# A change to a kernel

A Trainium2 kernel in raw Bass. Each change is traced through the code before it is run; then its result is given, and at the end why.

## The inputs

From the reference program:

~~~python
D_MODEL = 1024
BATCH = 1
SEQ = 2048
DEPTH = 1
DEC_BATCH = 1
DEC_SEQ = 32
PAST_LEN = 1024
CHUNK = 64
D_MIX = D_MODEL
ML_HEADS = 4
ML_DIM = 128
ML_WIDTH = ML_HEADS * ML_DIM
SB_HEADS = 8
SB_DIM = 64
SB_WIDTH = SB_HEADS * SB_DIM
Q_BLOCK = 128
D_FF = 2816
CONV_W = 3
EPS = 1e-6
SPLIT_SIZES = (ML_WIDTH, ML_WIDTH, ML_WIDTH, ML_WIDTH, ML_HEADS, ML_HEADS, SB_WIDTH, SB_WIDTH, SB_WIDTH)
D_IN = 4 * ML_WIDTH + 2 * ML_HEADS + 3 * SB_WIDTH
kernel_name = "hymba_mlstm_stickbreaking_convffn_step"
_drawn_inputs = setup_inputs
def setup_inputs(seed: int = 0) -> dict:
    key = jax.random.key(seed)
    ks = jax.random.split(key, 32)
    nrm = lambda k, shape: jax.random.normal(k, shape, jnp.float32)
    return {
        "x_prompt": nrm(ks[0], (BATCH, SEQ, D_MODEL)),
        "x_sample": nrm(ks[1], (DEC_BATCH, DEC_SEQ, D_MODEL)),
        "c_prompt": nrm(ks[2], (BATCH, D_MODEL)),
        "c_sample": nrm(ks[3], (DEC_BATCH, D_MODEL)),
        "state_mlstm_c": 0.1 * nrm(ks[4], (DEPTH, DEC_BATCH, ML_HEADS, ML_DIM, ML_DIM)),
        "state_mlstm_n": 0.5 * nrm(ks[5], (DEPTH, DEC_BATCH, ML_HEADS, ML_DIM)),
        "state_mlstm_m": 0.5 * nrm(ks[6], (DEPTH, DEC_BATCH, ML_HEADS)),
        "cache_sb_k": nrm(ks[7], (DEPTH, DEC_BATCH, PAST_LEN, SB_HEADS, SB_DIM)),
        "cache_sb_v": nrm(ks[8], (DEPTH, DEC_BATCH, PAST_LEN, SB_HEADS, SB_DIM)),
        "state_ffn_conv": nrm(ks[9], (DEPTH, DEC_BATCH, CONV_W - 1, 2 * D_FF)),
        "w_ada": 0.5 * D_MODEL ** -0.5 * nrm(ks[10], (DEPTH, D_MODEL, 6 * D_MODEL)),
        "b_ada": 0.01 * nrm(ks[11], (DEPTH, 6 * D_MODEL)),
        "norm1_w": 1.0 + 0.02 * nrm(ks[12], (DEPTH, D_MODEL)),
        "w_in": D_MODEL ** -0.5 * nrm(ks[13], (DEPTH, D_MODEL, D_IN)),
        "b_ig": 0.1 * nrm(ks[14], (DEPTH, ML_HEADS)),
        "b_fg": 3.0 + 0.5 * nrm(ks[15], (DEPTH, ML_HEADS)),
        "ml_norm_w": 1.0 + 0.02 * nrm(ks[16], (DEPTH, ML_HEADS, ML_DIM)),
        "sb_q_norm_w": 1.0 + 0.02 * nrm(ks[17], (DEPTH, SB_DIM)),
        "sb_k_norm_w": 1.0 + 0.02 * nrm(ks[18], (DEPTH, SB_DIM)),
        "sb_out_norm_w": 1.0 + 0.02 * nrm(ks[19], (DEPTH, SB_WIDTH)),
        "w_out": D_MIX ** -0.5 * nrm(ks[20], (DEPTH, D_MIX, D_MODEL)),
        "norm2_w": 1.0 + 0.02 * nrm(ks[21], (DEPTH, D_MODEL)),
        "w_up": D_MODEL ** -0.5 * nrm(ks[22], (DEPTH, D_MODEL, 2 * D_FF)),
        "w_conv": CONV_W ** -0.5 * nrm(ks[23], (DEPTH, CONV_W, 2 * D_FF)),
        "b_conv": 0.01 * nrm(ks[24], (DEPTH, 2 * D_FF)),
        "w_down": D_FF ** -0.5 * nrm(ks[25], (DEPTH, D_FF, D_MODEL)),
    }
def setup_inputs(seed=0):
    import zlib
    import numpy as np
    out = dict(_drawn_inputs(seed))
    spreads = {}
    factors = {'cache_sb_k': 4.362,
     'b_fg': 2.693,
     'ml_norm_w': 8.0,
     'sb_q_norm_w': 8.0,
     'sb_k_norm_w': 2.823,
     'sb_out_norm_w': 8.0,
     'norm2_w': 2.784,
     'b_conv': 8.0}
    for name, (base, spread) in spreads.items():
        noise = np.random.default_rng([zlib.crc32(name.encode()), seed]).standard_normal(out[name].shape)
        drawn = base * np.exp(spread * noise) if base else spread * noise
        out[name] = __import__('jax').numpy.asarray(drawn.astype(out[name].dtype))
    for name, factor in factors.items():
        out[name] = (out[name] * factor).astype(out[name].dtype)
    return out
~~~

## The kernel

This version passes the check below. Parts that the changes do not touch are left out, as marked.

~~~python
from contextlib import ExitStack
import numpy as np
import concourse.bass as bass
from concourse import mybir
F32 = mybir.dt.float32
F32R = mybir.dt.float32r
ACT = mybir.ActivationFunctionType
ALU = mybir.AluOpType
AX = mybir.AxisListType
P = 128
D = 1024
KD = D // P
SEQ, DEC, PAST = 2048, 32, 1024
NPT = SEQ // P
NT = NPT + 1
TOK = NT * P
MH, MD = 4, 128
SH, SD = 8, 64
W5 = 512
# ... lines 20 to 22 left out
FAR = -1e30
NPB = PAST // P
NMOD = 2 * KD
# ... lines 26 to 32 left out
def at_least(eng, sem, value):
    if not (isinstance(value, int) and value <= 0):
        eng.wait_ge(sem, value)
def tok(t):
    return bass.ds(t * P, P)
class Kernel:
# ... lines 39 to 41 left out
    def sem(self, name):
        self.nsem += 1
        self.own.append(self.nc.alloc_semaphore(f"{name}_{self.nsem}"))
        return self.own[-1]
# ... lines 46 to 49 left out
    def sems(self, *names):
        return [self.sem(n) for n in names]
    def scratch(self, name, shape, dt=F32):
        self.d[name] = self.nc.dram_tensor(name, shape, dt, kind="Internal").ap()
        return self.d[name]
def sbuf(nc, ctx, name, shape, dt=F32):
    return ctx.enter_context(nc.sbuf_tensor(name, shape, dt))
def psum(nc, ctx, name, shape):
    return ctx.enter_context(nc.psum_tensor(name, shape, F32))
def modulation(k, c):
    nc, d = k.nc, k.d
    loaded, bias_in, zero, sig_ready, silu_ready, mod_psum, rows_ready, mod_turned, mod_ready, scale1, lead = k.sems(
# ... lines 62 to 64 left out
    w_in = [k.sem(f"w_ada_loaded{n}") for n in range(NCH)]
    with ExitStack() as s:
        wa = sbuf(nc, s, "w_ada_sb", [P, NCH, KD, W5])
        cT = sbuf(nc, s, "cT", [P, KD, 2])
        sg = sbuf(nc, s, "sg", [P, KD, 2])
        sc, n2 = c["silu_c"], c["norm2"]
# ... lines 71 to 76 stand in the diff
        @block.sync
        def _(sp):
            sp.dma_start(cT[:], d["c_T"]).then_inc(loaded, 16)
            src = d["w_ada"].rearrange("(k p) n -> p k n", p=P)
            for n in range(NCH):
                sp.dma_start(wa[:, n], src[:, :, n * W5:(n + 1) * W5]).then_inc(w_in[n], 16)
# ... lines 83 to 91 stand in the diff
            nc.gpsimd.memset(c["fold"][:], 0.0).then_inc(zero, 1)
            nc.gpsimd.memset(c["one"][:], 1.0).then_inc(zero, 1)
            pool.wait_ge(zero, 9)
# ... lines 95 to 105 stand in the diff
            for n in range(2):
                pool.wait_ge(zero, 14 + n)
# ... lines 108 to 115 stand in the diff
            act.dma_start(bias[:], d["b_ada"][:, 0:NCH * W5].to_broadcast([2, NCH * W5])).then_inc(bias_in, 16)
            act.dma_start(n1[:], d["norm1_T"]).then_inc(bias_in, 16)
            act.dma_start(n2[:], d["norm2_T"]).then_inc(bias_in, 16)
# ... lines 119 to 121 left out
        def _(dve):
# ... lines 123 to 125 left out
            for n in range(NCH):
                dve.wait_ge(mod_psum, n + 1)
                nc.vector.tensor_tensor(rows[:, n], pm[:, n], bias[:, n * W5:(n + 1) * W5], ALU.add).then_inc(rows_ready, 1)
# ... lines 129 to 136 left out
        def _(pe):
# ... lines 138 to 143 left out
            pe.wait_ge(zero, 16)
            pe.wait_ge(rows_ready, NCH)
            for j in range(NMOD):
                mm = nc.tensor.transpose(pt[:, j], rows[:, j // 4, j % 4 * P:(j % 4 + 1) * P], c["ident"][0:2, 0:2])
# ... lines 148 to 163 left out
def normalise(k, c, src, scale, shift0, hH, hL, name="a"):
    nc, d = k.nc, k.d
    NX = 4
    x_in = [k.sem(f"x_loaded{n}") for n in range(NX)]
    BY_ACT = 2
    act_part, ssq_ready, std_ready, rstd_ready, x_scaled, x_turned, h_full, h_high, h_low = k.sems(
        "act_part_ready", "squares_summed", "std_ready", "rstd_ready", "x_scaled", "x_turned", "h_full", "h_high", "h_low")
    with ExitStack() as s:
# ... lines 172 to 175 left out
        pT = psum(nc, s, name + "npT", [P, 2, D])
# ... lines 177 to 179 left out
        def _(sp):
            def load(i):
                at_least(sp, x_turned, i.t - NX + 1)
                sp.dma_start(x[:, i.j], src[tok(i.t), :]).then_inc(x_in[i.j], 16)
            turns_of_four(sp, load)
        @block.scalar
        def _(act):
# ... lines 187 to 193 left out
            def slot(i):
                if i.within(3):
                    spread(i.ahead(3))
                which = 1 if isinstance(i.t, int) and i.t == NPT else 0
# ... lines 198 to 204 left out
                nc.scalar.activation(hH[:, :, tok(i.t)], tmp[:, i.u], ACT.Copy).then_inc(h_high, 1)
# ... lines 206 to 209 left out
        def _(dve):
# ... lines 211 to 215 left out
            def slot(i):
                if i.within(2):
                    scale_rows(i.ahead(2))
                which = 1 if isinstance(i.t, int) and i.t == NPT else 0
# ... lines 220 to 231 left out
        def _(pool):
            def low(i):
                pool.wait_ge(h_high, i.t + 1)
                nc.gpsimd.tensor_tensor(hL[:, :, tok(i.t)], tmp[:, i.u], hH[:, :, tok(i.t)].bitcast(F32),
                                        ALU.subtract).then_inc(h_low, 1)
# ... lines 237 to 247 left out
def project(k, c, hH, hL, w_dram, group0, n_groups, out_dram, normed):
    nc, d = k.nc, k.d
    NB, NS, NR, NW = 5 if normed else 6, 4, 4, 11 if normed else 12
    raw_in = [k.sem(f"w_raw_loaded{n}") for n in range(NR)]
    w_high, w_low, w_used, summed, taken = k.sems("w_high", "w_low", "w_used", "projected", "psum_taken")
    stored = [k.sem(f"proj_stored{n}") for n in range(NS)]
    if normed:
# ... lines 255 to 260 stand in the diff
    with ExitStack() as s:
        raw = sbuf(nc, s, f"praw{group0}", [P, NR, W5])
# ... lines 263 to 266 left out
        if normed:
            nst = sbuf(nc, s, "pnst", [P, 2, 3, SH])
# ... lines 269 to 275 stand in the diff
        def stored_before(eng, g, t):
            rank, per = t // NS, len(range(t % NS, NT, NS))
# ... lines 278 to 280 left out
        def _(sp):
            def load(g, kk, first=False):
                if not (first and kk < NR):
                    sp.wait_ge(w_low, g * KD + kk - NR + 1)
                sp.dma_start(raw[:, kk % NR],
                             w_dram[bass.ds(group0 + g, 1), kk * P:(kk + 1) * P, :].rearrange("o p n -> (o p) n")
                             ).then_inc(raw_in[kk % NR], 16)
            def group(g, last):
                for t in range(NT):
# ... lines 290 to 292 left out
                    dst = out_dram[bass.ds(group0 + g, 1), t * P:(t + 1) * P, :].rearrange("o p n -> (o p) n")
                    sp.dma_start(dst, stage[:, t % NS]).then_inc(stored[t % NS], 16)
# ... lines 295 to 300 left out
            for n in range(NS):
                sp.wait_ge(stored[n], 16 * n_groups * len(range(n, NT, NS)))
        @block.scalar
        def _(act):
            def split(g, kk, free=False):
                act.wait_ge(raw_in[kk % NR], 16 * (g * (KD // NR) + kk // NR + 1))
                if not free and kk < AHEAD:
                    act.wait_ge(summed, (g - 1) * NT)
                elif not free:
                    act.wait_ge(w_used, (g - 1) * (KD - AHEAD) + kk - AHEAD + 1)
                nc.scalar.activation(wH[:, slot(act, g, kk), :], raw[:, kk % NR].unsqueeze(1),
                                     ACT.Copy).then_inc(w_high, 1)
            def take(g, t, last):
                stored_before(act, g, t)
                if normed:
                    rank = t // NS
                    at_least(act, turned, g * NT + t - NS + 1 if rank else (g - 1) * NT + max(range(t % NS, NT, NS)) + 1)
                act.wait_ge(summed, g * NT + t + 1)
                nc.scalar.activation(stage[:, t % NS], acc[:, t % NB], ACT.Sigmoid if last and not normed else ACT.Copy)\
                    .then_inc(taken, 1)
            def std(g, t):
                act.wait_ge(reduced, g * NT + t + 1)
                nc.scalar.activation(nst[:, t % 2, 1], nst[:, t % 2, 0], ACT.Sqrt, bias=c["eps"][:],
                                     scale=1.0 / SD).then_inc(std_ready, 1)
# ... lines 325 to 331 stand in the diff
                        take_turned(g * NT + t - 2)
                    take(g, t, last)
                    if normed:
                        std(g, t)
                    if t % 2 == 1 and t // 2 < AHEAD and not last:
                        split(g + 1, t // 2, free=first)
                if not last:
                    for kk in range(AHEAD, KD):
                        split(g + 1, kk)
# ... lines 341 to 346 left out
            if n_groups > 1:
                group(n_groups - 1, True)
            for n in range(n_groups * NT - 2, n_groups * NT) if normed else ():
                take_turned(n)
        @block.gpsimd
        def _(pool):
            if normed:
# ... lines 354 to 362 stand in the diff
                nc.gpsimd.tensor_tensor(wL[:, at, :], raw[:, kk % NR].unsqueeze(1),
                                        wH[:, at, :].bitcast(F32), ALU.subtract).then_inc(w_low, 1)
            if normed:
                for kk in range(KD):
                    split_low(0, kk)
                for g in range(n_groups):
                    for t in range(NT):
                        if t % 2 == 1 and t // 2 < AHEAD and g + 1 < n_groups:
# ... lines 371 to 373 left out
                    for kk in range(AHEAD, KD):
                        if g + 1 < n_groups:
                            split_low(g + 1, kk)
                for n in range(n_groups * NT - 2, n_groups * NT):
# ... lines 378 to 383 stand in the diff
                        split_low(g, kk)
        if normed:
            @block.vector
            def _(dve):
# ... lines 388 to 396 stand in the diff
                        nc.vector.tensor_tensor(sq[:, t % 2], st, st, ALU.mult).then_inc(squared, 1)
                        dve.wait_ge(squared, n + 1)
                        nc.vector.tensor_reduce(nst[:, t % 2, 0], sq[:, t % 2].rearrange("p (h e) -> p h e", e=SD),
                                                AX.X, ALU.add).then_inc(reduced, 1)
                        dve.wait_ge(std_ready, n + 1)
                        nc.vector.reciprocal(nst[:, t % 2, 2], nst[:, t % 2, 1]).then_inc(rstd_ready, 1)
                        dve.wait_ge(rstd_ready, n + 1)
# ... lines 404 to 411 stand in the diff
                at = [slot(pe, g, kk) for kk in range(KD)]
                for t in range(NT):
                    if t >= NB:
                        pe.wait_ge(taken, g * NT + t - NB + 1)
                    elif t == 0 and not first:
                        pe.wait_ge(taken, g * NT)
                    for kk in range(KD):
# ... lines 419 to 421 left out
                        for n, (a, w) in enumerate(((hH, wH), (hL, wH), (hH, wL))):
# ... lines 423 to 427 left out
                    mm.then_inc(summed, 1)
                    if normed and g * NT + t >= 2:
# ... lines 430 to 436 stand in the diff
            group(0, True)
            if normed:
# ... lines 439 to 441 left out
            elif n_groups > 1:
                with pe.Fori(1, n_groups) as g:
                    group(g, False)
def project_gates(k, c, hH, hL):
    nc, d = k.nc, k.d
    raw_in, high, low, summed, taken, stored = k.sems("wg_loaded", "wg_high", "wg_low", "gates_summed", "gates_taken",
                                                      "gates_stored")
    spans = [(n * W5, W5) for n in range(SEQ // W5)] + [(SEQ, P)]
    with ExitStack() as s:
# ... lines 451 to 463 left out
        def _(dve):
# ... lines 465 to 467 left out
            nc.vector.tensor_tensor(wL[:], raw[:], wH[:].bitcast(F32), ALU.subtract).then_inc(low, 1)
# ... lines 469 to 472 left out
        def _(pe):
            pe.wait_ge(low, 1)
            for n, (a, w) in enumerate(spans):
                for kk in range(KD):
                    for m, (wt, h) in enumerate(((wH, hH), (wH, hL), (wL, hH))):
                        mm = nc.tensor.matmul(acc[:, n, 0:w], wt[:, kk], h[:, kk, a:a + w],
                                              start=(kk == 0 and m == 0), stop=(kk == KD - 1 and m == 2))
# ... lines 480 to 503 stand in the diff
        of = sbuf(nc, s, "aof", [P, RO, SD])
        Z = psum(nc, s, "a_z", [P, NZ, W5])
        X = psum(nc, s, "a_x", [P, NX, W5])
        O = psum(nc, s, "a_out", [P, 2, W5])
        block = s.enter_context(nc.Block())
        def blocks(n):
            h, i, g = chunks[n]
            return range(W4 * g, min(W4 * g + W4, i + 1))
# ... lines 512 to 519 left out
        def last_of(r):
            h, i = divmod(r, NPT)
            return h * PER + sum(j // W4 + 1 for j in range(i + 1)) - 1
        def by_act(n):
            return n % 2 == 0
        def part(ring, depth, n):
            return ring[:, n % depth, 0:width(n)]
        def carry(n):
# ... lines 528 to 577 stand in the diff
        def _(act):
            def E(n):
                at = part(S, RS, n)
                if by_act(n):
                    act.wait_ge(z_ready, n + 1)
                    at_least(act, turned, n - RS + 1)
                    nc.scalar.activation(at, part(Z, NZ, n), ACT.Abs).then_inc(folded, 1)
                    act.wait_ge(folded, n // 2 + 1)
                else:
                    act.wait_ge(bounded, n // 2 + 1)
                nc.scalar.activation(at, at, ACT.Exp, scale=-1.0).then_inc(e_ready, 1)
            def L(n):
                at = part(S, RS, n)
                act.wait_ge(e_ready, n + 1)
                nc.scalar.activation(at, at, ACT.Ln, bias=1.0).then_inc(l_ready, 1)
            def weights(n):
# ... lines 594 to 611 stand in the diff
            def bound(n):
                if not by_act(n):
                    dve.wait_ge(z_ready, n + 1)
                    at_least(dve, turned, n - RS + 1)
                    v.tensor_scalar(part(S, RS, n), part(Z, NZ, n), -BOUND, None, ALU.max).then_inc(bounded, 1)
            def softplus(n):
                dve.wait_ge(l_ready, n + 1)
                at = part(S, RS, n)
                if by_act(n):
                    v.scalar_tensor_tensor(out=at, in0=part(Z, NZ, n), scalar=0.0, in1=at, op0=ALU.min,
                                           op1=ALU.subtract).then_inc(n_ready, 1)
                else:
                    v.scalar_tensor_tensor(out=at, in0=at, scalar=-1.0, in1=part(Z, NZ, n), op0=ALU.mult,
                                           op1=ALU.min).then_inc(n_ready, 1)
            def later(n):
                buf, a, b = carry(n)
                dve.wait_ge(n_ready, n + 1)
                at_least(dve, c_ready, n)
                if row(n) >= 2:
                    dve.wait_ge(x_ready, last_of(row(n) - 2) + 1)
                v.tensor_tensor_scan(buf[:, a:b][:, ::-1], part(S, RS, n)[:, ::-1], part(Z, NZ, n)[:, ::-1],
                                     buf[:, b:b + 1], ALU.add, ALU.subtract).then_inc(c_ready, 1)
            def out(n):
                r = row(n)
                if n == last_of(r):
                    dve.wait_ge(av_done, n + 1)
# ... lines 638 to 644 stand in the diff
            def exponent(n):
                buf, a, b = carry(n)
# ... lines 647 to 674 stand in the diff
                    mm = nc.tensor.matmul(to, Q[:, b, half, i * P:(i + 1) * P], K[:, b, span], start=(half == 0),
                                          stop=(half == 1), skip_group_check=True)
                if top(n):
                    mm = nc.tensor.matmul(to[:, width(n) - P:], c["far_r"][:], c["ident_r"][:], start=False, stop=True,
                                          skip_group_check=True)
                mm.then_inc(z_ready, 1)
            def turn(n):
                pe.wait_ge(x_ready, n + 1)
                at_least(pe, a_ready, n - NX + 1)
                src, to = part(S, RS, n), part(X, NX, n)
                for j in range(len(blocks(n))):
                    mm = nc.tensor.transpose(to[:, j * P:(j + 1) * P], src[:, j * P:(j + 1) * P], c["ident"][:])
                mm.then_inc(turned, 1)
            def av(n):
                h, i, g = chunks[n]
                r = row(n)
                pe.wait_ge(a_ready, n + 1)
                if top(n):
                    at_least(pe, o_taken, r - 1)
                    if i == 0:
                        pe.wait_ge(v_in[h % 2], 16 * (h // 2 + 1))
# ... lines 696 to 700 left out
                mm.then_inc(av_done, 1)
            pipeline((z, 3), (turn, -1), (av, -2))
def attention_sample(k, c, w_out):
    nc, d = k.nc, k.d
    N, NZ, W = NPB + 1, 3, SH * DEC
    qk_high, qk_low, qk_turned, qk_taken, v_in, v_high, v_low, w_in = k.sems(
        "qk_high", "qk_low", "qk_turned", "qk_taken", "v_loaded", "v_high", "v_low", "w_out_loaded")
    (q_in, k_in, z_ready, z_bound, e_ready, l_ready, sp_raw, sp_ready, high, low, later_ready, z_full, a_ready, ah_ready,
     al_ready, av_done, zeroed, o_taken, folded, fold_taken, stored) = k.sems(
# ... lines 710 to 712 left out
    with ExitStack() as s:
        q = sbuf(nc, s, "bq", [P, 2, SH, P], F32R)
        K = sbuf(nc, s, "bK", [P, N, SH, P], F32R)
        V = sbuf(nc, s, "bV", [P, N, SH, 2, SD], F32R)
        xq = sbuf(nc, s, "bxq", [P, SH, SD])
        xk = sbuf(nc, s, "bxk", [P, N, W5])
# ... lines 719 to 728 left out
        pT = psum(nc, s, "b_turn", [P, 2, 4, P])
        block = s.enter_context(nc.Block())
        heads = lambda ap: ap.rearrange("p (h t) -> p h t", t=DEC)
# ... lines 732 to 738 left out
                sp.dma_start(x[:, 0], d["proj_out"][g, own, :]).then_inc(sem, 16)
# ... lines 740 to 751 left out
        def _(act):
            def parts_high(i):
# ... lines 754 to 759 left out
                src = xq[:] if i == 0 else xk[:, i - 1].rearrange("p (h e) -> p h e", e=SD)
# ... lines 761 to 789 left out
        def _(dve):
            v = nc.vector
            def bound(m):
# ... lines 793 to 795 left out
                v.tensor_scalar(ring["E"][:, m % 2], Z[:, m % NZ, 0:W], 41.0, None, ALU.min).then_inc(z_bound, 1)
            for i in range(N + 1):
                src = xq[:] if i == 0 else xk[:, i - 1].rearrange("p (h e) -> p h e", e=SD)
# ... lines 799 to 814 left out
                v.tensor_tensor(at, ring["L"][:, m % 2], Z[:, m % NZ, 0:W], ALU.max).then_inc(sp_raw, 1)
                if m == 0:
                    dve.wait_ge(sp_raw, 1)
                    v.tensor_tensor(heads(at), heads(at), over_heads(c["keep"]), ALU.mult).then_inc(sp_ready, 1)
# ... lines 819 to 846 left out
                g.tensor_copy(ring["SH"][:, m % 2], ring["SP"][:, m % 2]).then_inc(high, 1)
# ... lines 848 to 907 left out
def gate_rows(k, c, gc, dec):
    nc, d = k.nc, k.d
    (loaded, mask_ready, biased, abs_ready, e_ready, l_ready, lf_ready, padded, b_ready, m_ready, mp_ready, u_ready, args_ready,
     w_ready, stored, zeroed, turned, taken, dec_args, dec_sum) = k.sems(
# ... lines 912 to 914 left out
    with ExitStack() as s:
        def row(name):
            return sbuf(nc, s, name, [MH, NT, P])
        IG, FG, AB, LF, B, M, U, G, cm = map(row, ("rIG", "rFG", "rAB", "rLF", "rB", "rM", "rU", "rG", "rcm"))
# ... lines 919 to 962 left out
        def _(dve):
# ... lines 964 to 1000 left out
            for n in range(0, NT, 5):
                m = min(5, NT - n)
                src = pw[:, n // 5, 0:m * 96].rearrange("p (n q x) -> p n q x", q=3, x=32)[:, :, :, 0:MH]
# ... lines 1004 to 1010 left out
                mm = nc.tensor.transpose(pw[:, n // 5, (n % 5) * 96:(n % 5 + 1) * 96], W[:, n], c["ident"][0:96, 0:96])
            mm.then_inc(turned, 1)
            pe.wait_ge(dec_args, 1)
            nc.tensor.matmul(pd[:, 0:NT * MH], c["nones"][0:MH, :], dd[:].rearrange("h n g -> h (n g)"),
                             start=True, stop=True).then_inc(dec_sum, 1)
def mlstm(k, c, gc, dec):
# ... lines 1017 to 1032 left out
    with ExitStack() as s:
# ... lines 1034 to 1051 left out
        pT = psum(nc, s, "mpT", [P, 3, W5])
# ... lines 1053 to 1057 left out
        heads = lambda ap: ap.rearrange("p (b h) e -> p b h e", b=2)
# ... lines 1059 to 1070 left out
        def _(sp):
            sp.dma_start(C[1][:], d["c_init"]).then_inc(state_in, 16)
            sp.dma_start(bias[:], d["b_ada"][:, NMOD * P:].to_broadcast([2, NM * P])).then_inc(bias_in, 16)
            def body(t, u, r, first):
                if not first:
                    sp.wait_ge(turned, t - 1)
                    sp.wait_ge(vw_ready, t - 1)
                    sp.wait_ge(d_ready, t - 1)
                for n in range(3):
                    sp.dma_start(x[:, u, n].rearrange("p h e -> p (h e)"), d["proj_out"][n, tok(t), :]).then_inc(qkv_in[u], 16)
                sp.wait_ge(ones_ready, 2)
                sp.dma_start(LG[0:1, u], d["ug_d"][0:1, :, tok(t)]).then_inc(ug_in[u], 16)
                sp.dma_start(RU[1:2, u], d["ug_d"][1:2, :, tok(t)]).then_inc(ug_in[u], 16)
                if not (isinstance(t, int) and t == NPT):
                    if not first:
                        sp.wait_ge(mod_psum, t - 1)
                    sp.dma_start(wa[:, u], d["w_ada"].rearrange("(k p) n -> p k n", p=P)
                                 [:, :, bass.ds(t * 2 * P + NMOD * P, 2 * P)]).then_inc(w_in[u], 16)
# ... lines 1089 to 1105 left out
            def body(t, u, r, first):
                pool.wait_ge(h_ready, t + 1)
                pool.dma_start(d["h_d"][tok(t), :], H[:, u].rearrange("p h e -> p (h e)")).then_inc(stored[u], 16)
# ... lines 1109 to 1113 left out
            def body(t, u, r, first):
                act.wait_ge(qkv_in[u], 48 * r + 48)
                if not first:
                    act.wait_ge(turned, t - 1)
                    act.wait_ge(u_ready, t - 1)
                nc.scalar.activation(ks[:, u], x[:, u, 1], ACT.Copy, scale=MD ** -0.5).then_inc(k_scaled, 1)
                nc.scalar.activation(VI[:, u, :, 0:MD], x[:, u, 2], ACT.Copy).then_inc(v_ready, 1)
                act.wait_ge(turned, t + 1)
                nc.scalar.activation(T[:, u, 0], pT[:, 0].rearrange("p (h e) -> p h e", e=P), ACT.Copy).then_inc(q_taken, 1)
                act.wait_ge(dm_ready, t + 1)
                at_least(act, sw_ready, t)
                nc.scalar.activation(WX[:], DM[:], ACT.Exp).then_inc(w_ready, 1)
# ... lines 1126 to 1277 left out
def output_projection(k, c, raw):
    nc, d = k.nc, k.d
    x_in = [k.sem(f"tile_loaded{n}") for n in range(4)]
# ... lines 1281 to 1287 left out
    with ExitStack() as s:
# ... lines 1289 to 1300 left out
        pT = psum(nc, s, "epT", [P, 2, D])
# ... lines 1302 to 1314 left out
            def load(i):
                at_least(sp, turned, i.t - 3)
                sp.dma_start(y[:, i.j, 0:W5], d["h_d"][tok(i.t), :]).then_inc(x_in[i.j], 16)
                sp.dma_start(y[:, i.j, W5:], d["o_d"][tok(i.t), :]).then_inc(x_in[i.j], 16)
                sp.dma_start(o[:, i.j], d["proj_out"][4, tok(i.t), :]).then_inc(x_in[i.j], 16)
# ... lines 1320 to 1369 left out
        def _(dve):
# ... lines 1371 to 1387 left out
            def low(i):
# ... lines 1389 to 1436 left out
def ffn_up(k, c, hH, hL):
    nc, d = k.nc, k.d
    NV = 5
    WT = (SEQ + DEC) // NV
# ... lines 1441 to 1445 left out
     turned, ends_taken, ends_stored, history_set, stored) = k.sems(
# ... lines 1447 to 1449 left out
    with ExitStack() as s:
# ... lines 1451 to 1453 left out
        U = sbuf(nc, s, "fU", [P, 2, NU])
        V = sbuf(nc, s, "fV", [P, 2, SEQ + DEC])
# ... lines 1456 to 1467 left out
        def _(sp):
            for t, n in ((cw, "w_conv_T"), (cb, "b_conv_T"), (cs, "conv_state_T")):
                sp.dma_start(t[:], d[n]).then_inc(consts_in, 16)
            def load(i, first):
                for j in range(2):
                    if not first:
                        sp.wait_ge(w_low, 2 * i + j - 1)
                    sp.dma_start(raw[:, j], d["w_up"].rearrange("(q p) n -> p q n", p=P)
                                 [:, :, bass.ds(j * FF + i * P, P)]).then_inc(raw_in[j], 16)
# ... lines 1477 to 1493 left out
        def _(act):
            def split(i, j, free=False):
                act.wait_ge(raw_in[j], 16 * i + 16)
                if not free:
                    act.wait_ge(up_done, NV * (2 * i + j - 1))
                nc.scalar.activation(wH[:, j], raw[:, j], ACT.Copy).then_inc(w_high, 1)
# ... lines 1500 to 1531 left out
        def _(pool):
            def body(i, first):
                for j in range(2):
                    pool.wait_ge(w_high, 2 * i + j + 1)
                    if not first:
                        pool.wait_ge(up_done, NV * (2 * i + j - 1))
                    nc.gpsimd.tensor_tensor(wL[:, j], raw[:, j], wH[:, j].bitcast(F32), ALU.subtract).then_inc(w_low, 1)
            pairs(pool, body)
        @block.vector
        def _(dve):
# ... lines 1542 to 1572 left out
            def body(i, first):
                if first:
                    dve.wait_ge(zeroed, 1)
                conv(i, 0, first)
                conv(i, 1, first)
                dve.wait_ge(silu_ready, i + 1)
                dve.wait_ge(conv_done, 2 * i + 2)
                v.tensor_tensor(V[:, 0], V[:, 0], V[:, 1], ALU.mult).then_inc(act_ready, 1)
# ... lines 1581 to 1584 left out
        def _(pe):
            def body(i, first):
                for j in range(2):
                    n = 2 * i + j
                    pe.wait_ge(w_high, n + 1)
                    pe.wait_ge(w_low, n + 1)
                    for w in range(NV):
                        at_least(pe, up_taken, NV * (n - 1) + w + 1 if not first or j else 0)
                        dst, cols = acc[:, w, 0:WT], slice(w * WT, (w + 1) * WT)
                        for kk in range(KD):
                            for m, (a, h) in enumerate(((wH, hH), (wH, hL), (wL, hH))):
                                mm = nc.tensor.matmul(dst, a[:, j, kk], h[:, kk, cols],
                                                      start=(kk == 0 and m == 0), stop=(kk == KD - 1 and m == 2))
                        mm.then_inc(up_done, 1)
# ... lines 1599 to 1605 left out
def ffn_down(k, c):
# ... lines 1607 to 1610 left out
    x_in = [k.sem("x1_loaded0"), k.sem("x1_loaded1")]
# ... lines 1612 to 1615 left out
    with ExitStack() as s:
# ... lines 1617 to 1635 left out
        def half_tiles(eng, half, body, start=0):
# ... lines 1637 to 1649 left out
        def _(sp):
            def weights(half, kk):
# ... lines 1652 to 1656 left out
            def load(i):
                if not i.first:
                    sp.wait_ge(a_low, i.n - 1)
                sp.dma_start(a[:, i.b, :, 0:i.width],
                             d["act_d"][bass.ds(i.t, 1), :, :, 0:i.width].rearrange("o p n e -> (o p) n e"))\
                    .then_inc(act_in[i.b], 16)
                if not i.first:
                    sp.wait_ge(y_ready, i.n - 1)
                sp.dma_start(x[:, i.b], d["x1_d"][tok(i.t), i.cols]).then_inc(x_in[i.b], 16)
# ... lines 1666 to 1670 left out
            for n in range(2):
                src = d["mods"][n:n + 1, (5 * KD - NMOD) * P:(6 * KD - NMOD) * P]
# ... lines 1673 to 1699 left out
        def _(act):
            def split(half):
                for kk in range(NF):
                    q = half * NF + kk
                    act.wait_ge(raw_in[q % NR], 16 * (q // NR) + 16)
                    if half and kk < NF - 1:
                        act.wait_ge(w_used, kk + 1)
                    elif half:
                        act.wait_ge(down_done, NT)
                    nc.scalar.activation(wH[:, kk], raw[:, q % NR], ACT.Copy).then_inc(w_high, 1)
# ... lines 1710 to 1719 left out
        def _(dve):
            v = nc.vector
            def low(i):
# ... lines 1723 to 1725 left out
                v.tensor_tensor(aL[:, i.b, :, 0:i.width], a[:, i.b, :, 0:i.width], aH[:, i.b, :, 0:i.width].bitcast(F32),
                                ALU.subtract).then_inc(a_low, 1)
            def finish(i):
# ... lines 1729 to 1733 left out
                dve.wait_ge(x_in[b], 16 * i.r + 16)
# ... lines 1735 to 1756 left out
        def _(pe):
            def body(i):
                w, start = i.width, isinstance(i.t, int) and i.t == 0
                pe.wait_ge(a_high, i.n + 1)
                pe.wait_ge(a_low, i.n + 1)
                if not i.first:
                    pe.wait_ge(gated, i.n - 1)
                for kk in range(NF):
                    if start:
                        pe.wait_ge(w_low[kk % 2], i.half * (NF // 2) + kk // 2 + 1)
                    for n, (l, m) in enumerate(((aH, wH), (aL, wH), (aH, wL))):
                        mm = nc.tensor.matmul(acc[0:w, i.b], l[:, i.b, kk, 0:w], m[:, kk], start=(kk == 0 and n == 0),
                                              stop=(kk == NF - 1 and n == 2))
                    if i.sample and i.half == 0:
                        mm.then_inc(w_used if kk < NF - 1 else down_done, 1)
                if not (i.sample and i.half == 0):
                    mm.then_inc(down_done, 1)
            for half in range(2):
                half_tiles(pe, half, body)
def build(nc, dram):
# ... lines 1777 to 1783 stand in the diff
        k.scratch("x1_d", [TOK, D])
# ... lines 1785 to 1793 stand in the diff
            c[name] = sbuf(nc, ctx, name, shape, dt)
        modulation(k, c)
        k.end_phase()
        with ExitStack() as s:
            hH = sbuf(nc, s, "h1H", [P, KD, TOK], F32R)
            hL = sbuf(nc, s, "h1L", [P, KD, TOK], F32R)
            normalise(k, c, dram["x_all"], c["A1"], 0, hH, hL)
# ... lines 1801 to 1878 left out
    for n, rows in enumerate((slice(0, SEQ), slice(SEQ, SEQ + DEC))):
# ... lines 1880 to 1884 left out
def kernel(**inputs):
# ... lines 1886 to 1889 left out
    dram = {n: nc.dram_tensor(n, a.shape, mybir.dt.from_np(a.dtype), kind="ExternalInput").ap() for n, a in arrays.items()}
    for n, shape in OUTS.items():
        dram[n] = nc.dram_tensor(n, shape, F32, kind="ExternalOutput").ap()
# ... lines 1893 to 1895 left out
~~~

## The check

Each version is built for the chip and then run in the instruction-level simulator with its race detector on. The run must end, and the outputs must be finite and agree with the reference within bounds. A version can fail by a data race, a semaphore race, a deadlock, NaN or inf, wrong values, a read of memory that it has not written, or a refusal by the build. The simulator fills memory that was never written with NaN and refuses most reads of bytes that still belong to an earlier tile.

## Change 1, to the kernel above

~~~diff
--- before.py
+++ after.py
@@ -71,6 +71,7 @@
         rows = sbuf(nc, s, "mod_rows", [2, NCH, W5])
         bias = sbuf(nc, s, "b_ada_rows", [2, NCH * W5])
         n1 = sbuf(nc, s, "n1", [P, KD])
+        tri, far = sbuf(nc, s, "tri", [P, P]), sbuf(nc, s, "far", [P, P])
         pm = psum(nc, s, "pm", [2, NCH, W5])
         pt = psum(nc, s, "pt", [P, NMOD, 2])
         block = s.enter_context(nc.Block())
@@ -83,9 +84,9 @@
         @block.gpsimd
         def _(pool):
             nc.gpsimd.memset(c["ident"][:], 0.0).then_inc(zero, 1)
-            nc.gpsimd.memset(c["tri"][:], -1.0).then_inc(zero, 1)
+            nc.gpsimd.memset(tri[:], -1.0).then_inc(zero, 1)
             nc.gpsimd.memset(c["keep"][:], 1.0).then_inc(zero, 1)
-            nc.gpsimd.memset(c["far"][:], 0.0).then_inc(zero, 1)
+            nc.gpsimd.memset(far[:], 0.0).then_inc(zero, 1)
             nc.gpsimd.memset(c["farc"][:], 0.0).then_inc(zero, 1)
             nc.gpsimd.memset(c["nones"][:], -1.0).then_inc(zero, 1)
             nc.gpsimd.memset(c["eps"][:], EPS).then_inc(zero, 1)
@@ -95,11 +96,11 @@
             sel = nc.gpsimd.affine_select
             sel(out=c["ident"][:], in_=c["ident"][:], compare_op=ALU.not_equal, fill=1.0, base=0,
                 pattern=[[-1, P]], channel_multiplier=1).then_inc(zero, 1)
-            sel(out=c["tri"][:], in_=c["tri"][:], compare_op=ALU.is_ge, fill=0.0, base=0,
+            sel(out=tri[:], in_=tri[:], compare_op=ALU.is_ge, fill=0.0, base=0,
                 pattern=[[-1, P]], channel_multiplier=1).then_inc(zero, 1)
             sel(out=c["keep"][:], in_=c["keep"][:], compare_op=ALU.is_gt, fill=0.0, base=0,
                 pattern=[[1, P]], channel_multiplier=-1).then_inc(zero, 1)
-            sel(out=c["far"][:], in_=c["far"][:], compare_op=ALU.is_gt, fill=FAR, base=0,
+            sel(out=far[:], in_=far[:], compare_op=ALU.is_gt, fill=FAR, base=0,
                 pattern=[[1, P]], channel_multiplier=-1).then_inc(zero, 1)
             sel(out=c["farc"][:], in_=c["farc"][:], compare_op=ALU.is_ge, fill=FAR, base=0,
                 pattern=[[1, P]], channel_multiplier=-1).then_inc(zero, 1)
@@ -108,8 +109,8 @@
                 sel(out=c["fold"][:], in_=c["fold"][:], compare_op=ALU.not_equal, fill=1.0, base=-SD * n,
                     pattern=[[-1, SD]], channel_multiplier=1).then_inc(zero, 1)
             pool.wait_ge(zero, 16)
-            nc.gpsimd.tensor_copy(c["tri_r"][:], c["tri"][:]).then_inc(zero, 1)
-            nc.gpsimd.tensor_copy(c["far_r"][:], c["far"][:]).then_inc(zero, 1)
+            nc.gpsimd.tensor_copy(c["tri_r"][:], tri[:]).then_inc(zero, 1)
+            nc.gpsimd.tensor_copy(c["far_r"][:], far[:]).then_inc(zero, 1)
             nc.gpsimd.tensor_copy(c["ident_r"][:], c["ident"][:]).then_inc(zero, 1)
         @block.scalar
         def _(act):
@@ -255,6 +256,7 @@
         squared, reduced, std_ready, rstd_ready, scaled, weighted, norm_in, q_scaled, turned, turn_taken = k.sems(
             "squared", "reduced", "std_ready", "rstd_ready", "scaled", "weighted", "norm_w_loaded", "q_weight_scaled",
             "qk_turned", "turn_taken")
+        turn_low, low_stored = k.sems("turn_low", "low_stored")
         turn_stored = [k.sem("turn_stored0"), k.sem("turn_stored1")]
     done = weighted if normed else taken
     AHEAD = NW - KD
@@ -269,7 +271,8 @@
             nw = sbuf(nc, s, "pnw", [P, 2, SD])
             sq = psum(nc, s, "psq", [P, 2, W5])
             pT = psum(nc, s, "ppT", [P, 4, P])
-            xT = sbuf(nc, s, "pxT", [P, 2, 4, P])
+            xH = sbuf(nc, s, "pxH", [P, 2, 4, P], F32R)
+            xL = sbuf(nc, s, "pxL", [P, 4, P], F32R)
         block = s.enter_context(nc.Block())
         def slot(eng, g, kk):
             return bass.ds(eng.snap((g * KD + kk) % NW), 1)
@@ -325,7 +328,7 @@
             def take_turned(n):
                 act.wait_ge(turned, n + 1)
                 at_least(act, turn_stored[n % 2], 16 * (n // 2))
-                nc.scalar.activation(xT[:, n % 2], pT[:], ACT.Copy).then_inc(turn_taken, 1)
+                nc.scalar.activation(xH[:, n % 2], pT[:], ACT.Copy).then_inc(turn_taken, 1)
             def group(g, last, first=False):
                 for t in range(NT):
                     if normed and g * NT + t >= 2:
@@ -354,9 +357,11 @@
                 pool.dma_start(nw[:], d["sb_norms"]).then_inc(norm_in, 16)
             def store_turned(n):
                 g, t = n // NT, n % NT
-                pool.wait_ge(turn_taken, n + 1)
-                dst = d["qk_T"][g, :, :, t * P:(t + 1) * P].rearrange("(j a) e t -> (a e) j t", a=2)
-                pool.dma_start(dst, xT[:, n % 2]).then_inc(turn_stored[n % 2], 16)
+                pool.wait_ge(turn_low, n + 1)
+                to = [d["qk_T"][g, half, :, :, t * P:(t + 1) * P].rearrange("(j a) e t -> (a e) j t", a=2)
+                      for half in range(2)]
+                pool.dma_start(to[0], xH[:, n % 2].bitcast(F32)).then_inc(turn_stored[n % 2], 16)
+                pool.dma_start(to[1], xL[:].bitcast(F32)).then_inc(low_stored, 16)
             def split_low(g, kk):
                 pool.wait_ge(w_high, g * KD + kk + 1)
                 at = slot(pool, g, kk)
@@ -378,6 +383,7 @@
                     store_turned(n)
                 for u in range(2):
                     pool.wait_ge(turn_stored[u], 16 * n_groups * NT // 2)
+                pool.wait_ge(low_stored, 16 * n_groups * NT)
             else:
                 with pool.Fori(0, n_groups) as g:
                     for kk in range(KD):
@@ -388,9 +394,16 @@
                 dve.wait_ge(norm_in, 16)
                 nc.vector.tensor_scalar(nw[:, 0], nw[:, 0], SD ** -0.5, None, ALU.mult).then_inc(q_scaled, 1)
                 dve.wait_ge(q_scaled, 1)
-                with dve.Fori(0, n_groups) as g:
+                def turned_low(n):
+                    dve.wait_ge(turn_taken, n + 1)
+                    at_least(dve, low_stored, 16 * n)
+                    nc.vector.tensor_tensor(xL[:], pT[:], xH[:, n % 2].bitcast(F32),
+                                            ALU.subtract).then_inc(turn_low, 1)
+                for g in range(n_groups):
                     for t in range(NT):
                         n = g * NT + t
+                        if n >= 2:
+                            turned_low(n - 2)
                         st = stage[:, t % NS]
                         heads = st.rearrange("p (h e) -> p h e", e=SD)
                         dve.wait_ge(taken, n + 1)
@@ -404,8 +417,10 @@
                         nc.vector.tensor_tensor(heads, heads, nst[:, t % 2, 2].unsqueeze(2).to_broadcast([P, SH, SD]),
                                                 ALU.mult).then_inc(scaled, 1)
                         dve.wait_ge(scaled, n + 1)
-                        nc.vector.tensor_tensor(heads, heads, nw[:, bass.ds(g, 1), :].to_broadcast([P, SH, SD]),
+                        nc.vector.tensor_tensor(heads, heads, nw[:, g:g + 1, :].to_broadcast([P, SH, SD]),
                                                 ALU.mult).then_inc(weighted, 1)
+                for n in range(n_groups * NT - 2, n_groups * NT):
+                    turned_low(n)
         @block.tensor
         def _(pe):
             def group(g, first):
@@ -430,7 +445,7 @@
                         turn(g * NT + t - 2)
             def turn(n):
                 pe.wait_ge(weighted, n + 1)
-                at_least(pe, turn_taken, n)
+                at_least(pe, turn_low, n)
                 for j in range(4):
                     mm = nc.tensor.transpose(pT[:, j], stage[:, n % NT % NS, j * P:(j + 1) * P], c["ident"][:])
                 mm.then_inc(turned, 1)
@@ -480,24 +495,22 @@
                 mm.then_inc(summed, 1)
 def attention(k, c):
     nc, d = k.nc, k.d
-    NG, W4 = SEQ // W5, 4
+    W4 = 4
     chunks = [(h, i, g) for h in range(SH) for i in range(NPT) for g in reversed(range(i // W4 + 1))]
     N, PER = len(chunks), len(chunks) // SH
     NZ, NX, RS, RA, RO = 4, 2, 6, 3, 4
     BOUND = 41.0
-    x_in = [k.sem("qk_loaded0"), k.sem("qk_loaded1")]
+    qk_in = [k.sem("qk_loaded0"), k.sem("qk_loaded1")]
     v_in = [k.sem("v_loaded0"), k.sem("v_loaded1")]
-    (ops_high, ops_ready, zero_set, z_ready, e_ready, bounded, l_ready, n_ready, c_ready, x_ready, turned, a_ready,
-     av_done, o_taken, low, folded) = k.sems(
-        "operands_high", "operands_ready", "zero_set", "z_ready", "exp_ready", "z_bounded", "ln_ready",
-        "softplus_ready", "later_sum_ready", "exponent_ready", "exponent_turned", "a_ready", "av_done", "o_taken", "operand_low", "z_folded")
+    (zero_set, z_ready, folded, bounded, e_ready, l_ready, n_ready, c_ready, x_ready, turned, a_ready, av_done,
+     o_taken) = k.sems(
+        "zero_set", "z_ready", "z_folded", "z_bounded", "exp_ready", "ln_ready", "softplus_ready", "later_sum_ready",
+        "exponent_ready", "exponent_turned", "a_ready", "av_done", "o_taken")
     stored = [k.sem(f"o_stored{n}") for n in range(RO)]
     with ExitStack() as s:
         Q = sbuf(nc, s, "aq", [P, 2, 2, SEQ], F32R)
         K = sbuf(nc, s, "ak", [P, 2, SEQ], F32R)
         V = sbuf(nc, s, "av", [P, 2, NPT, SD])
-        xq = sbuf(nc, s, "axq", [P, 2, W5])
-        xk = sbuf(nc, s, "axk", [P, 2, W5])
         S = sbuf(nc, s, "aS", [P, RS, W5])
         C = sbuf(nc, s, "aC", [P, 2, SEQ + 1])
         A = sbuf(nc, s, "aA", [P, RA, W5])
@@ -528,50 +541,33 @@
             h, i, g = chunks[n]
             at = SEQ - (i + 1) * P + W4 * g * P
             return C[:, row(n) % 2], at, at + width(n)
-        SPLITS = {4 + 6 * G: G for G in range(NG)}
         def pipeline(*ops):
             for step in range(-max(lead for _, lead in ops), N - min(lead for _, lead in ops)):
                 for op, lead in ops:
                     if 0 <= step + lead < N:
                         op(step + lead)
-        def next_head(body):
-            def op(n):
-                h, at = divmod(n, PER)
-                if at in SPLITS and h + 1 < SH:
-                    body(h + 1, SPLITS[at], at)
-            return op
         @block.sync
         def _(sp):
-            def load(h, G):
-                n = h * NG + G
-                at_least(sp, ops_ready, n - 1)
-                for x, which in ((xq, 0), (xk, 1)):
-                    src = d["qk_T"][which, h:h + 1, :, G * W5:(G + 1) * W5].rearrange("o e t -> (o e) t")
+            def load(h):
+                b = h % 2
+                at_least(sp, z_ready, (h - 1) * PER)
+                for dst, which, flip in ((K[:, b], 1, 0), (Q[:, b, 0], 0, 0), (Q[:, b, 1], 0, 1)):
                     for half in range(2):
-                        sp.dma_start(x[half * SD:(half + 1) * SD, n % 2], src).then_inc(x_in[n % 2], 16)
-            def values(h):
+                        sp.dma_start(dst[half * SD:(half + 1) * SD].bitcast(F32), d["qk_T"][which, half ^ flip, h, :, 0:SEQ]
+                                     ).then_inc(qk_in[b], 16)
                 at_least(sp, av_done, (h - 1) * PER)
-                sp.dma_start(V[:, h % 2], d["proj_out"][3, 0:SEQ, h * SD:(h + 1) * SD]
-                             .rearrange("(b p) e -> p b e", p=P)).then_inc(v_in[h % 2], 16)
+                sp.dma_start(V[:, b], d["proj_out"][3, 0:SEQ, h * SD:(h + 1) * SD]
+                             .rearrange("(b p) e -> p b e", p=P)).then_inc(v_in[b], 16)
             def store(r):
                 h, i = divmod(r, NPT)
                 sp.wait_ge(o_taken, r + 1)
                 sp.dma_start(d["o_d"][tok(i), h * SD:(h + 1) * SD], of[:, r % RO]).then_inc(stored[r % RO], 16)
-            load(0, 0)
-            load(0, 1)
-            values(0)
-            load(0, 2)
-            load(0, 3)
+            load(0)
             for h in range(SH):
-                more = h + 1 < SH
-                if more:
-                    load(h + 1, 0)
-                    load(h + 1, 1)
-                    values(h + 1)
+                if h + 1 < SH:
+                    load(h + 1)
                 for i in range(NPT):
                     store(h * NPT + i)
-                    if more and i in (7, 9):
-                        load(h + 1, 2 if i == 7 else 3)
             for n in range(RO):
                 sp.wait_ge(stored[n], 16 * SH * NPT // RO)
         @block.scalar
@@ -594,18 +590,8 @@
                 act.wait_ge(turned, n + 1)
                 at_least(act, av_done, n - RA + 1)
                 nc.scalar.activation(part(A, RA, n), part(X, NX, n), ACT.Exp).then_inc(a_ready, 1)
-            def split(h, G, at=0):
-                n, b, span = h * NG + G, h % 2, slice(G * W5, (G + 1) * W5)
-                act.wait_ge(x_in[n % 2], 64 * (n // 2 + 1))
-                at_least(act, z_ready, (h - 1) * PER)
-                cp = nc.scalar.activation
-                cp(K[:, b, span], xk[:, n % 2], ACT.Copy)
-                cp(Q[:, b, 0, span], xq[:, n % 2], ACT.Copy)
-                cp(Q[:, b, 1, span], xq[:, n % 2], ACT.Copy).then_inc(ops_high, 1)
             act.preload_act_table_set("natural_log_exp_and_others")
-            for G in range(NG):
-                split(0, G)
-            pipeline((E, 2), (L, 1), (weights, -1), (next_head(split), 0))
+            pipeline((L, 1), (E, 2), (weights, -1))
         @block.vector
         def _(dve):
             v = nc.vector
@@ -638,7 +624,7 @@
                     at_least(dve, stored[r % RO], 16 * (r // RO))
                     v.tensor_copy(of[:, r % RO], O[:, r % 2, 0:SD]).then_inc(o_taken, 1)
             dve.wait_ge(zero_set, 1)
-            pipeline((softplus, 0), (later, 0), (bound, 2), (out, -4))
+            pipeline((softplus, 0), (bound, 3), (later, 0), (out, -4))
         @block.gpsimd
         def _(pool):
             tt = nc.gpsimd.tensor_tensor
@@ -647,28 +633,15 @@
                 pool.wait_ge(c_ready, n + 1)
                 at = part(S, RS, n)
                 tt(at, at, buf[:, a + 1:b + 1], ALU.add).then_inc(x_ready, 1)
-            def split(h, G, at=0):
-                n, b, span = h * NG + G, h % 2, slice(G * W5, (G + 1) * W5)
-                first, second = slice(0, SD), slice(SD, P)
-                pool.wait_ge(ops_high, n + 1)
-                at_least(pool, x_ready, 0 if h == 0 else (h - 1) * PER + at + 1)
-                for m, (dst, x, rows) in enumerate(((K[:, b, span], xk[:, n % 2], second),
-                                                    (Q[:, b, 0, span], xq[:, n % 2], second),
-                                                    (Q[:, b, 1, span], xq[:, n % 2], first))):
-                    at_least(pool, low, 2 * n + m if m else 0)
-                    tt(dst[rows], x[rows], dst[rows].bitcast(F32), ALU.subtract).then_inc(low if m < 2 else ops_ready, 1)
-                pool.wait_ge(ops_ready, n + 1)
             nc.gpsimd.memset(C[:, :, SEQ:], 0.0).then_inc(zero_set, 1)
-            pool.wait_ge(zero_set, 1)
-            for G in range(NG):
-                split(0, G)
-            pipeline((exponent, 0), (next_head(split), 0))
+            pipeline((exponent, 0))
         @block.tensor
         def _(pe):
             def z(n):
                 h, i, g = chunks[n]
                 b, to = h % 2, part(Z, NZ, n)
-                pe.wait_ge(ops_ready, h * NG + i // W4 + 1)
+                if n % PER == 0:
+                    pe.wait_ge(qk_in[b], 96 * (h // 2 + 1))
                 at_least(pe, c_ready, n - NZ + 1)
                 span = slice(g * W5, g * W5 + width(n))
                 for half in range(2):
@@ -1777,7 +1750,7 @@
     with ExitStack() as ctx:
         k = Kernel(nc, ctx, dram)
         k.scratch("mods", [2, (6 * KD - NMOD) * P])
-        dram["qk_T"] = k.scratch("qk_rows", [2, SH, SD, P + TOK])[:, :, :, P:]
+        k.scratch("qk_T", [2, 2, SH, SD, TOK])
         dram["o_d"] = k.scratch("o_rows", [P + TOK, W5])[P:, :]
         k.scratch("h_d", [TOK, W5])
         k.scratch("ug_d", [2, MH, TOK])
@@ -1785,9 +1758,7 @@
         k.scratch("act_d", [NT, P, NF, P])
         k.scratch("gates_d", [8, TOK])
         c = {}
-        for name, shape, dt in (("ident", [P, P], F32), ("ident_r", [P, P], F32R), ("tri", [P, P], F32),
-                                ("tri_r", [P, P], F32R), ("keep", [P, P], F32), ("far", [P, P], F32),
-                                ("far_r", [P, P], F32R), ("farc", [P, P], F32), ("nones", [P, P], F32),
+        for name, shape, dt in (("ident", [P, P], F32), ("ident_r", [P, P], F32R), ("tri_r", [P, P], F32R), ("keep", [P, P], F32), ("far_r", [P, P], F32R), ("farc", [P, P], F32), ("nones", [P, P], F32),
                                 ("fold", [P, SD], F32), ("eps", [P, 1], F32), ("one", [P, 1], F32), ("mod", [P, 48, 2], F32),
                                 ("A1", [P, KD, 2], F32), ("A2", [P, KD, 2], F32), ("silu_c", [P, KD, 2], F32),
                                 ("norm2", [P, KD], F32)):
~~~

### Trace

**Step 1. The hunks.**
- `modulation`: `tri` and `far` become phase-local SBUF tensors. The memsets, selects and copies are renamed, and the `zero` counts are unchanged.
- `project`: new semaphores `turn_low` and `low_stored`. `xT` is replaced by `xH` (two slots) and `xL` (one slot), both F32R.
- `take_turned` writes `xH`. `store_turned` waits on `turn_low` and issues two DMAs into `qk_T[g, half]`. Pool gains a final `low_stored` wait.
- The vector block gains `turned_low`, which reads PSUM `pT` and `xH` and writes `xL`. Its `Fori` is unrolled. PE `turn` waits on `turn_low`.
- `attention`: `xq`, `xk`, both `split` functions and four semaphores are removed. `load(h)` DMAs straight into `K`, `Q` and `V`; those into `K` and `Q` are counted on `qk_in`. The scalar and vector pipelines are reordered. `z` waits on `qk_in`.
- `build`: `qk_T` becomes `[2, 2, SH, SD, TOK]`, and `c["tri"]` and `c["far"]` are dropped.

**Step 2. `tri`, `far`.** Each is still written by memset and select, then copied after `pool.wait_ge(zero, 16)`. The printed later uses name `c["far_r"]` and `c["keep"]`. Other uses of `c["tri"]` or `c["far"]` would lie in left-out lines.

**Step 3. Bank `pT`.** It is `[P, 4, P]` fp32, 2 KiB, one bank, and now has three users. `turn(n)` writes it and increments `turned`. `take_turned(n)` reads it after `turned >= n + 1`. `turned_low(n)` reads it after `turn_taken >= n + 1`. Can the two readers collide? The Trainium skill, "PSUM — Partial Sum Buffer", counts read against read as a collision. The scalar read of tile n is complete before the vector read starts. The next scalar read needs `turn(n+1)`, which waits `at_least(pe, turn_low, n + 1)`, the completion of `turned_low(n)`. The three accesses form a chain. `turned_low` has one PSUM input, and it writes F32R from VectorE.

**Step 4. `xH` and `xL` reuse.** `take_turned(n)` overwrites slot `n % 2`. The DMA of n-2 is covered by `turn_stored[n % 2] >= 16 * (n // 2)`: n=2 needs 16, and n=33 needs 256. The vector read at n-2 precedes that DMA through `turn_low`. `turned_low(n)` waits `low_stored >= 16 * n`. Only one `xL` store is in flight at a time, because store n needs `turn_low >= n + 1`, so each threshold has a single meaning. With 34 tiles the finals are 272 for each `turn_stored` and 544 for `low_stored`. The vector write to `xL` and the DMA reading it are ordered by `pool.wait_ge(turn_low, n + 1)`.

**Step 5. A cycle in `project`?** At tile n, vector first runs `turned_low(n-2)`.
- It needs `take_turned(n-2)`, which scalar issues before `take(n)`.
- That needs `turn(n-2)`, which PE issues after the matmuls of tile n. It waits on `weighted >= n - 1` and on `turned_low(n-3)`, both earlier on vector.
- It also needs `store_turned(n-3)` on Pool. The call is in lines 371 to 373, left out. The tail loop over n=32,33 implies a lag of two.
- Pool's `split_low` at odd t needs scalar's `split`, which follows `std(t)` and so needs vector's `reduced` at t.
- In the worse order, Pool at t runs `split_low` before `store_turned(t-2)`. Vector at tile t needs only store t-3, issued at Pool step t-1, so it proceeds.
- At the group boundary n=17, vector needs `take_turned(15)`, which follows scalar's `split(1, kk)` for kk of 3 and above. Those wait on `w_used` from group 0 and on raw loads gated by `w_low`. Pool reaches them after store 14, which needs only `turned_low(14)` at vector tile 16.

Every edge points backwards.

**Step 6. Layout.** `pT[:, j]` holds columns `j*128` onward, so partition `(a e)` is head `2j + a`, matching `"(j a) e t -> (a e) j t"`. `K` takes high on partitions 0–63 and low on 64–127. `Q[:, b, 0]` is high then low, and `Q[:, b, 1]` is low then high. The removed `split` subtracted on `second`, `second`, `first`, which gives the same arrangement. All of `0:SEQ` is written by tiles 0–15 in an earlier phase. Whether `attention_sample` reads `qk_T` is not printed; its visible load reads `proj_out`.

**Step 7. DMA into F32R tensors.** The Trainium skill, "DMA: Bandwidth & Descriptors", says a float32r destination casts and is therefore limited to the GpSimd path. Both sides here are F32 through `.bitcast(F32)`, so the SP copy has no cast. The values were rounded by the engines that wrote `xH` and `xL`. On whether a matmul may read as F32R bytes that a DMA wrote as F32, the Trainium skill does not say; this stays an open build risk.

**Step 8. `qk_in` counts.** Six DMAs of 16 give 96 per load. Heads 0 and 1 wait 96, and head 7 waits 384. PER is 4·(1+2+3+4) = 40. `load(h)` waits `z_ready >= (h - 1) * 40`, so every `z` of head h-2, the last reader of buffer b, is complete. The wait for head h-2 on `qk_in[b]` has passed by then. Later `z` calls of a head follow the wait on the same PE queue. `load(h+1)` blocks SP on `av_done >= h * 40`, which concerns head h-1, whose stores are already issued. `z(40(h+1))` needs `load(h+1)`, issued before the stores of head h. No cycle arises.

**Step 9. Scalar order.** At step s it runs `L(s+1)`, `E(s+2)`, `weights(s-1)`. `L(s+1)` waits on `e_ready >= s + 2`, from `E(s+1)` at step s-1. `E(s+2)` for even n needs `z(s+2)` and `turn(s-4)`; for odd n it needs `bound(s+2)`.

**Step 10. Vector order.** At step s it runs `softplus(s)`, `bound(s+3)`, `later(s)`, `out(s-4)`. Does `bound(s+3)` ahead of `later(s)` block it?
- `z(s+3)` waits `c_ready >= s`, which is `later(s-1)`, already issued. With NZ=4 the margin is exactly enough.
- PE reaches `z(s+3)` after `turn(s-2)` and `av(s-3)`. These need `exponent(s-2)`, `weights(s-4)`, `weights(s-3)` and `out` of an older row.
- `weights(s-3)` sits at scalar step s-2, behind `E(s)`, whose `bound(s)` ran at vector step s-3.
- The latest row end that `av(s-3)` waits for is chunk s-5, whose `out` ran at step s-1.
- `bound(s+3)` waits `turned >= s - 2`, which is `turn(s-3)`, the last reader of slot `(s+3) % 6`.
- At the start, `bound(1)` runs at step -2 and needs only `z(1)`, which has no `c_ready` wait.
- Bank `Z[(s+3) % 4]` differs from `Z[s % 4]`, and scalar reads only even chunks before `softplus`.

All of these resolve.

**Step 11. Removed waits.** `pool.wait_ge(zero_set, 1)` guarded `C[:, :, SEQ:]`. `exponent(0)` reads up to column `b`, which is SEQ. It waits `c_ready >= 1`, and vector waited on `zero_set` before `later(0)`, so the order is carried through vector. The `x_ready` and `low` waits served only the removed subtractions.

**Step 12. Space.** `xH` plus `xL` is 6 KiB against 4 KiB for `xT`. Dropping `tri` and `far` frees 1 KiB, a net gain of 1 KiB. The total cannot be formed, since lines 263 to 266 are left out. `attention` shrinks by 8 KiB.

**Step 13. Weighing.** No race, miscount or cycle appears in the printed lines. The riskiest new access is the vector read of `pT`, closed by `dve.wait_ge(turn_taken, n + 1)` and `at_least(pe, turn_low, n)`. The remaining risks are a build refusal over the F32R operands filled by DMA or over the extra 1 KiB. The forecast is a pass.

Verdict before the run: it passes the check (chance of passing: 66 in 100).

### Result

The version passed the check. It also gave the right result on a Trainium2 chip.

## Why change 1 passed

A near version deadlocked:

~~~text
DeadlockException: Deadlock detected!
simulate(): machine quiescent with 45 timeline(s) still parked — deadlock:
  core 0 I-2951: parked on SemWait { wait: SyncWait { sync_type: semaphore, id: 118, ant_name: Some("weighted_66"), wait_mode: sem_ge_imm, wait_value: Some(18), wait_reg: None }, receive_overhead_ns: 0 }
  core 0 I-3169: parked on SemWait { wait: SyncWait { sync_type: semaphore, id: 121, ant_name: Some("qk_turned_69"), wait_mode: sem_ge_imm, wait_value: Some(17), wait_reg: None }, receive_overhead_ns: 4 }
[cut]
~~~

From that version to this one:

~~~diff
--- before.py
+++ after.py
@@ -403,4 +403,6 @@
                     for t in range(NT):
                         n = g * NT + t
+                        if n >= 2:
+                            turned_low(n - 2)
                         st = stage[:, t % NS]
                         heads = st.rearrange("p (h e) -> p h e", e=SD)
@@ -418,6 +420,4 @@
                         nc.vector.tensor_tensor(heads, heads, nw[:, g:g + 1, :].to_broadcast([P, SH, SD]),
                                                 ALU.mult).then_inc(weighted, 1)
-                        if n >= 2:
-                            turned_low(n - 2)
                 for n in range(n_groups * NT - 2, n_groups * NT):
                     turned_low(n)
~~~

The tightest place is where `turned_low` sits in the vector loop at the group boundary, with NT = 17. Scalar issues `take_turned(g * NT + t - 2)` before `take(g, t, last)`. At t = 0 of group 1, `take` waits on `turned` for `(g - 1) * NT + max(range(t % NS, NT, NS)) + 1`, which is 16 + 1 = 17, so `turn(16)` must finish before tile 17 is taken. `turn(16)` waits `at_least(pe, turn_low, n)`, so it needs `turned_low(15)`.

The passing version issues `turned_low(n - 2)` at the top of tile n, ahead of `dve.wait_ge(taken, n + 1)`. At n = 17, `turned_low(15)` runs without needing `take` of tile 17.

The near version issued it after the `weighted` multiply. Vector at tile 17 waits `taken >= 18`, scalar's `take` waits `turned >= 17`, `turn(16)` waits `turn_low >= 16`, and `turned_low(15)` sits behind vector's wait. The message shows the wait on `qk_turned_69` for 17, likely that `take`; `take_turned(16)` waits the same value but comes later on scalar. The wait on `weighted_66` for 18 is a bystander behind the cycle; the message does not name its engine.

The rule comes from the code: on an in-order queue, an instruction that a wait depends on must be issued before that wait. The earlier kernel was safe because `turn` waited on `turn_taken`, which scalar raises before `take`.

The trace in hindsight. Step 5 decided it by starting from vector running `turned_low(n-2)` first, but it missed the tightest edge: `take` at t = 0 of group 1 waiting `turned >= 17`, which needs `turned_low(15)`. Its "Every edge points backwards" holds, without that edge having been tested.

Step 1 miscounts: `attention` loses three semaphores (`ops_high`, `ops_ready`, `low`; the `k.sems` list goes from 16 to 13), not four, and `x_in` is only renamed `qk_in`.

Step 5 rested on left-out lines for the `store_turned` call and its order against `split_low`; steps 2, 6 and 12 also named left-out lines. The build and the chip run settle the open doubts: step 7's DMA through `.bitcast(F32)` into F32R operands, step 12's extra 1 KiB, and stale uses of `c["tri"]`, `c["far"]` or `qk_T`.

To carry over. When a change makes a producer wait on a new engine's semaphore (here `turn` on `turn_low`), list every existing wait on that producer's own semaphore, including the special value at a group boundary, and check that the new instruction is issued on its queue before the wait that depends on it.
